# A change to a kernel

A Trainium2 kernel in raw Bass. Each change is traced through the code before it is run; then its result is given, and at the end why.

## The inputs

From the reference program:

~~~python
D_MODEL = 1024
BATCH = 1
SEQ = 1024
DEPTH = 1
DEC_BATCH = 1
DEC_SEQ = 64
PAST_LEN = 2048
CHUNK = 64
Q_BLOCK = 128
EPS = 1e-6
NEG_INF = -1e30
SSM_WIDTH = D_MODEL // 2
SSM_GROUP = 16
SSM_GROUPS = SSM_WIDTH // SSM_GROUP
SSM_STATE = 64
DT_MIN = 0.001
DT_MAX = 0.1
N_HEADS = 8
HEAD_DIM = 64
ATTN_WIDTH = N_HEADS * HEAD_DIM
IDX_HEADS = 8
IDX_DIM = 32
IDX_WEIGHT_SCALE = (IDX_HEADS * IDX_DIM) ** -0.5
TOPK_MAX = 256
N_GROUPS = 4
EXPERTS_PER_GROUP = 4
N_EXPERTS = N_GROUPS * EXPERTS_PER_GROUP
EXPERT_DIM = 256
TOP_K_IN_GROUP = 2
IN_SPLITS = (SSM_WIDTH, ATTN_WIDTH, HEAD_DIM, HEAD_DIM, IDX_HEADS * IDX_DIM, IDX_DIM, IDX_HEADS, D_MODEL, D_MODEL)
IN_WIDTH = sum(IN_SPLITS)
IN_OFFSETS = tuple(int(o) for o in np.cumsum(IN_SPLITS)[:-1])
kernel_name = 'chunk_causal_s5_dsa_hmoe_step'
~~~

The reference program's inputs, by name, type and shape:

~~~text
x_prompt: float32 [1, 1024, 1024]
x_sample: float32 [1, 64, 1024]
cache_k: float32 [1, 1, 2048, 64]
cache_v: float32 [1, 1, 2048, 64]
cache_kidx: float32 [1, 1, 2048, 32]
state_ssm_re: float32 [1, 1, 32, 64]
state_ssm_im: float32 [1, 1, 32, 64]
c_prompt: float32 [1, 1024]
c_sample: float32 [1, 1024]
w_ada: float32 [1, 1024, 6144]
b_ada: float32 [1, 6144]
w_in: float32 [1, 1024, 3496]
ssm_a_re: float32 [1, 32, 64]
ssm_a_im: float32 [1, 32, 64]
ssm_log_dt: float32 [1, 32]
ssm_b_re: float32 [1, 32, 64, 16]
ssm_b_im: float32 [1, 32, 64, 16]
ssm_c_re: float32 [1, 32, 16, 64]
ssm_c_im: float32 [1, 32, 16, 64]
ssm_d: float32 [1, 512]
w_glu: float32 [1, 512, 2048]
q_gain: float32 [1, 64]
k_gain: float32 [1, 64]
kidx_gain: float32 [1, 32]
w_attn_out: float32 [1, 512, 1024]
w_out: float32 [1, 1024, 1024]
w_route_group: float32 [1, 1024, 4]
b_route_group: float32 [1, 4]
w_route_expert: float32 [1, 1024, 16]
b_route_expert: float32 [1, 16]
w_gate: float32 [1, 16, 1024, 256]
w_up: float32 [1, 16, 1024, 256]
w_down: float32 [1, 16, 256, 1024]
~~~

## The kernel

This version passes the check below. Parts that the changes do not touch are left out, as marked.

~~~python
import math
from contextlib import ExitStack
import concourse.bass as bass
from concourse import mybir
F32 = mybir.dt.float32
BF16 = mybir.dt.bfloat16
I32 = mybir.dt.int32
ALU = mybir.AluOpType
ACT = mybir.ActivationFunctionType
AX = mybir.AxisListType
P = 128
D = 1024
KD = D // P
SEQ, DEC = 1024, 64
NT = SEQ + DEC
PT = SEQ // P
TILES = PT + 1
# ... lines 18 to 22 left out
IH, ID = 8, 32
TOPK = 256
G, ST, J = 32, 64, 16
PAIR = G // 2
T = 8
NCH = SEQ // T
SCH = DEC // T
COLS = NCH + 1 + SCH + 1
S0 = NCH + 1
NG, EPG, NE, FD = 4, 4, 16, 256
RING = 3
MAXT = (2 * NT + NE * P) // P
# ... lines 35 to 39 left out
def rows_of(t):
    return P if t < PT else DEC
class Chain:
    def __init__(self, engine, sem):
        self.engine, self.sem, self.n = engine, sem, 0
# ... lines 45 to 50 left out
def constants(nc, m):
    made = m.sem("constants_made")
    with nc.Block() as block:
        @block.gpsimd
        def _(pool):
            step = Chain(pool, made)
            step(nc.gpsimd.memset(m.ident[:, :], 0.0))
            step(nc.gpsimd.affine_select(out=m.ident[:, :], in_=m.ident[:, :], compare_op=ALU.not_equal,
# ... lines 59 to 63 left out
def adaln_and_norm(nc, m, A):
    with ExitStack() as ctx:
        sb = lambda name, shape: ctx.enter_context(nc.sbuf_tensor(name, shape, F32))
# ... lines 67 to 80 left out
        c_in, c_t, c_s, ps, rowc, colt, colc = (m.sem("ad_" + k) for k in (
            "c_loaded", "c_transposed", "c_silu", "psum_ready", "rows_copied", "columns_transposed", "columns_copied"))
# ... lines 83 to 85 left out
        with nc.Block() as block:
            @block.sync
            def _(sp):
                def load_x(t):
                    src = A.x_prompt[0, t * P:(t + 1) * P, :] if t < PT else A.x_sample[0, :, :]
                    sp.dma_start(x[0:rows_of(t), t, :], src).then_inc(x_in[t], 16)
# ... lines 92 to 107 left out
            def _(pe):
                pe.wait_ge(c_in, 48)
                nc.tensor.transpose(m.ps[:, 7, 0:2 * KD], c16[:, :], m.ident[0:2 * KD, 0:2 * KD]).then_inc(c_t, 1)
# ... lines 111 to 118 left out
                for j in range(2 * KD):
                    i = nc.tensor.transpose(m.ps[:, 6, 2 * j:2 * j + 2], row[0:2, j * P:(j + 1) * P], m.ident[0:2, 0:2])
                i.then_inc(colt, 1)
                for t in range(TILES):
                    r = rows_of(t)
# ... lines 124 to 129 left out
                    for k in range(KD):
                        i = nc.tensor.transpose(m.ps[:, 4 + 2 * (t % 2) + k // 4, (k % 4) * P:(k % 4) * P + r],
                                                x[0:r, t, k * P:(k + 1) * P], m.ident[0:r, 0:r])
                    i.then_inc(tr, 1)
            @block.scalar
            def _(act):
# ... lines 136 to 139 left out
                for t in range(TILES):
                    r = rows_of(t)
# ... lines 142 to 149 left out
                for t in range(TILES):
                    r, s = rows_of(t), int(t == PT)
# ... lines 152 to 157 left out
            def _(dve):
# ... lines 159 to 165 left out
                for t in range(TILES):
                    r = rows_of(t)
# ... lines 168 to 175 left out
                for t in range(TILES):
                    r, s = rows_of(t), int(t == PT)
# ... lines 178 to 185 left out
def project(nc, m, A, O):
    with ExitStack() as ctx:
        sb = lambda name, shape: ctx.enter_context(nc.sbuf_tensor(name, shape, F32))
        w, wl = m.pj_w, m.pj_loaded
# ... lines 190 to 206 left out
        with nc.Block() as block:
            @block.sync
            def _(sp):
# ... lines 210 to 212 left out
                for t in range(TILES):
                    r = rows_of(t)
                    sl = slice(t * P, t * P + r)
# ... lines 216 to 233 left out
            def _(pe):
                def transposes(t):
                    r = rows_of(t)
# ... lines 237 to 239 left out
                    for j in range(8):
# ... lines 241 to 243 left out
                        i = nc.tensor.transpose(m.ps[:, 6 + j // 4, (j % 4) * P:(j % 4) * P + r], src, m.ident[0:r, 0:r])
                    i.then_inc(tr, 1)
                pe.wait_ge(gl, 48)
                nc.tensor.transpose(m.ps[0:HD, 7, 0:2], gqr[:, :], m.ident[0:2, 0:2]).then_inc(gqt, 1)
                pe.wait_ge(gqe, 1)
                pe.wait_ge(wl, 48)
                for t in range(TILES):
                    r = rows_of(t)
# ... lines 252 to 270 left out
            def _(act):
                act.wait_ge(gqt, 1)
                nc.scalar.copy(gq[0:HD, :], m.ps[0:HD, 7, 0:1])
                nc.scalar.copy(gq[HD:P, :], m.ps[0:HD, 7, 1:2]).then_inc(gqe, 1)
                for t in range(TILES):
                    r = rows_of(t)
# ... lines 277 to 282 left out
                    nc.scalar.copy(tok[0:r, t % 2, 0:512], m.ps[0:r, b, :])
                    nc.scalar.copy(m.tokqi[0:r, t % 2, :], m.ps[0:r, b + 1, 128:384])
                    nc.scalar.copy(tok[0:r, t % 2, 512:TW], m.ps[0:r, b + 1, 0:RW]).then_inc(tokr, 1)
# ... lines 286 to 294 left out
                    if t < T:
                        i = nc.scalar.copy(m.u[:, :, t, :], src.rearrange("c (g j) -> c g j", j=J))
                    else:
                        i = nc.scalar.copy(m.us[:, :], src)
                    i.then_inc(ue, 1)
            @block.vector
            def _(dve):
                step = Chain(dve, chain)
                def evacuate(t):
                    r = rows_of(t)
                    sl = slice(t * P, t * P + r)
# ... lines 306 to 314 left out
                for t in range(TILES):
                    r = rows_of(t)
# ... lines 317 to 338 left out
                    vd = m.v[:, t, :] if t < PT else m.vs[0:DEC, CB, :]
# ... lines 340 to 361 left out
def ssm_parameters(nc, m, A):
# ... lines 363 to 365 left out
    with ExitStack() as ctx:
        sb = lambda name, shape: ctx.enter_context(nc.sbuf_tensor(name, shape, F32))
        rows = sb("sp_rows", [PAIR, 5, P])
# ... lines 369 to 381 left out
        ld, lc = m.sem("sp_loaded"), m.sem("sp_c_loaded")
# ... lines 383 to 395 left out
        def load_c(engine, j):
            a = (A.ssm_c_re, A.ssm_c_im)[j]
            for q in range(PAIR):
                dst = cin[J * (q % 8):J * (q % 8 + 1), j, q // 8, :].rearrange("j (g p) -> j g p", g=2)
                engine.dma_start(dst, a[2 * q:2 * q + 2].rearrange("g j p -> j g p")).then_inc(lc if j == 0 else lc1, 16)
# ... lines 401 to 404 left out
        with nc.Block() as block:
            @block.sync
            def _(sp):
                for j, a in enumerate((A.ssm_a_re, A.ssm_a_im)):
                    sp.dma_start(rows[:, j, :], a.rearrange("(q g) p -> q (g p)", g=2)).then_inc(ld, 16)
                for j, a in enumerate((A.state_ssm_re, A.state_ssm_im)):
                    sp.dma_start(rows[:, 2 + j, :], a[0].rearrange("(q g) p -> q (g p)", g=2)).then_inc(ld, 16)
                sp.dma_start(ldt[:, :], A.ssm_log_dt.rearrange("(q g) -> q g", g=2)).then_inc(ld, 16)
                for j, a in enumerate((A.ssm_b_re, A.ssm_b_im)):
                    sp.dma_start(b[:, j, :, :], a.rearrange("(q g) p j -> (g p) q j", g=2)).then_inc(lc, 16)
                load_c(sp, 0)
                sp.dma_start(dd[:, :, :].rearrange("j g i -> j (g i)"),
                             A.ssm_d.rearrange("(o n) -> o n", o=1).broadcast_to([J, 512])).then_inc(lc, 16)
# ... lines 418 to 426 left out
            def _(pe):
# ... lines 428 to 437 left out
                def input_matrices(some):
                    for x in some:
# ... lines 440 to 443 left out
                        for y in range(4):
                            n = 4 * x + y
                            i = nc.tensor.transpose(m.ps[:, x % 6, P * y:P * (y + 1)],
                                                    wt[:, n // PAIR, n % PAIR, :, :].rearrange("p t j -> p (t j)"), m.ident[:, :])
# ... lines 448 to 450 left out
                for j in range(5):
                    i = nc.tensor.transpose(m.ps[:, 0, PAIR * j:PAIR * (j + 1)], rows[:, j, :], m.ident[0:PAIR, 0:PAIR])
                i.then_inc(tr, 1)
                mod_chunks(range(1, 4))
                pe.wait_ge(lc, 16 * (3 + PAIR))
                pe.wait_ge(lc1, 16 * PAIR)
                for j in range(4):
                    i = nc.tensor.transpose(m.ps[:, 1, P * j:P * (j + 1)], cin[:, j // 2, j % 2, :], m.ident[:, :])
# ... lines 459 to 466 left out
                for x in range(4):
                    if x == 3:
                        pe.wait_ge(kcp, 2)
                    for g in range(8 * x, 8 * x + 8):
                        h = slice(ST * (g % 2), ST * (g % 2 + 1))
# ... lines 472 to 480 left out
            def _(act):
# ... lines 482 to 493 left out
                for i, j in enumerate(ada):
# ... lines 495 to 497 left out
                    nc.scalar.copy(arow, m.ps[0:2, 6 + i % 2, 0:AC]).then_inc(aev, 1)
# ... lines 499 to 502 left out
            def _(dve):
# ... lines 504 to 507 left out
                v.tensor_copy(rows[:, 4, :].rearrange("q (g p) -> q g p", g=2), bc(ldt[:, :], 2, ST)).then_inc(ldp, 1)
# ... lines 509 to 552 left out
                dve.wait_ge(lc, 16 * (3 + PAIR))
                tv = tmp[:, 0:PAIR * J].rearrange("p (q j) -> p q j", j=J)
                cx.mul(bb[:, 0, :, :], bb[:, 1, :, :], bc(cr, 2, J), bc(ci, 2, J), b[:, 0, :, :], b[:, 1, :, :], tv)
                for q4 in range(4):
                    q = slice(4 * q4, 4 * q4 + 4)
# ... lines 558 to 565 left out
                for q4 in range(4):
                    q = slice(4 * q4, 4 * q4 + 4)
# ... lines 568 to 591 left out
                i = v.tensor_tensor(dd[:, :, :], dd[:, :, :], bc(m.ident[0:J, 0:J], 1, G), ALU.mult)
# ... lines 593 to 604 left out
def ssm_scan(nc, m, A, O):
    GQ, PQ = G // 4, PAIR // 4
    with ExitStack() as ctx:
        sb = lambda name, shape: ctx.enter_context(nc.sbuf_tensor(name, shape, F32))
# ... lines 609 to 622 left out
        with nc.Block() as block:
# ... lines 624 to 637 left out
            def _(pe):
                def inputs(q):
                    if q:
                        pe.wait_ge(zc, q)
                    for g in range(GQ):
                        src = m.u[:, GQ * q + g, :, :].rearrange("c t j -> c (t j)")
                        nc.tensor.transpose(m.ps[:, g // 4, (g % 4) * P:(g % 4 + 1) * P], src, m.ident[:, :])
                    pe.wait_ge(usl[q % 2], 16 * GQ * (q // 2 + 1))
                    for g in range(GQ):
                        i = nc.tensor.transpose(m.ps[:, 2, g * SCH:(g + 1) * SCH], us[q % 2][:, g, :, :].rearrange("c t j -> c (t j)"),
                                                m.ident[0:SCH, 0:SCH])
# ... lines 649 to 658 left out
                def rows(q, bank, r, cu, ch):
                    for n in range(PQ):
# ... lines 661 to 664 left out
                        for c in range(2):
                            for x in range(2):
                                h = slice(ST * x, ST * (x + 1))
# ... lines 668 to 671 left out
                def outputs(q):
# ... lines 673 to 677 left out
                    rows(q, 4, P, 1, 0).then_inc(yp, 1)
                    rows(q, 6, SCH, S0 + 1, S0).then_inc(ysp, 1)
                def transposes(q):
                    pe.wait_ge(ye, q + 1)
                    for t in range(T):
                        nc.tensor.transpose(m.ps[:, 4 + t // 4, (t % 4) * P:(t % 4 + 1) * P], y[q][:, t, :], m.ident[:, :])
                    pe.wait_ge(yse, q + 1)
                    for t in range(T):
                        i = nc.tensor.transpose(m.ps[:, 6, t * SCH:(t + 1) * SCH], ys[:, t, :], m.ident[0:SCH, 0:SCH])
# ... lines 687 to 696 left out
                for j in range(4):
                    i = nc.tensor.transpose(m.ps[0:PAIR, 3, j * P:(j + 1) * P], last[:, j, :], m.ident[:, :])
                i.then_inc(fp, 1)
            @block.scalar
            def _(act):
                def inputs(q):
                    act.wait_ge(up, q + 1)
                    for x in range(2):
                        nc.scalar.copy(uT[:, q % 2, 4 * x:4 * x + 4, 1:NCH + 1], m.ps[:, x, :].rearrange("p (g c) -> p g c", g=4))
                    nc.scalar.copy(uT[:, q % 2, :, S0 + 1:COLS],
# ... lines 707 to 710 left out
                for q in range(4):
# ... lines 712 to 724 left out
                    for x in range(2):
                        nc.scalar.copy(m.zT[:, q, 0:SEQ].rearrange("p (c t) -> p t c", t=T)[:, 4 * x:4 * x + 4, :],
                                       m.ps[:, 4 + x, :].rearrange("p (t c) -> p t c", t=4))
                    nc.scalar.copy(m.zT[:, q, SEQ:NT].rearrange("p (c t) -> p t c", t=T),
                                   m.ps[:, 6, 0:DEC].rearrange("p (t c) -> p t c", t=T)).then_inc(zte, 1)
            @block.vector
            def _(dve):
# ... lines 732 to 739 left out
                for q in range(4):
# ... lines 741 to 743 left out
                    qs = slice(PQ * q, PQ * (q + 1))
# ... lines 745 to 775 left out
SC_W = SC_SAMPLE + PAST + DEC
MK_COL = {t: P * sum(j + 1 for j in range(t)) for t in range(PT)}
MK_SAMPLE = P * sum(j + 1 for j in range(PT))
MK_W = MK_SAMPLE + PAST + DEC
def keys_of(t):
    return (P * (t + 1), MK_COL[t]) if t < PT else (PAST + DEC, MK_SAMPLE)
def pieces(n, size=1024):
    return [(k, min(size, n - k)) for k in range(0, n, size)]
def index_scores(nc, m, A):
# ... lines 785 to 787 left out
    units = [(i, t, k, w) for i, t in enumerate(tiles) for k, w in pieces(PAST + DEC if t == PT else P * (t + 1))]
    steps = [(i, t, k, w, h) for i, t, k, w in units for h in range(IH // 2 if t == PT else IH)]
    with ExitStack() as ctx:
        sb = lambda name, shape: ctx.enter_context(nc.sbuf_tensor(name, shape, F32))
# ... lines 792 to 795 left out
        other = sb("ix_other_half", [DEC, PAST + DEC])
        ps, rl, acc, qr, zero, wsl, ol = (m.sem("ix_" + n) for n in (
            "psum", "relu", "added", "queries_ready", "zeroed", "w_sample_loaded", "other_loaded"))
# ... lines 799 to 803 left out
        before = [next(n for n, s in enumerate(steps) if s[0] == i) for i in range(len(tiles))]
        with nc.Block() as block:
            @block.sync
            def _(sp):
# ... lines 808 to 811 left out
                for x in range(2):
                    sp.dma_start(ws[DEC * x:DEC * (x + 1), :], m.wi[0:DEC, PT, IH // 2 * x:IH // 2 * (x + 1)]).then_inc(wsl, 16)
                sp.wait_ge(acc, before[at + 1])
                sp.dma_start(other[:, :], m.sc[DEC:P, SC_SAMPLE:SC_SAMPLE + PAST + DEC]).then_inc(ol, 16)
            @block.gpsimd
            def _(pool):
# ... lines 818 to 820 left out
                for i, t in enumerate(tiles):
# ... lines 822 to 830 left out
                    for x in range(4):
                        rows = slice(ID * x, ID * (x + 1))
                        if t == PT:
                            j = nc.gpsimd.tensor_copy(qs[rows, x, :].rearrange("p (a n) -> p a n", a=2), m.qiT[rows, :, SEQ:NT])
                        else:
                            j = nc.gpsimd.tensor_copy(qz[rows, i % 2, x:IH:4, :], m.qiT[rows, :, t * P:(t + 1) * P])
                    j.then_inc(qr, 1)
            @block.tensor
            def _(pe):
                def cached_keys():
                    pe.wait_ge(dup, 2)
                    for g in range(2 * CB // 4):
                        if g >= 4:
                            pe.wait_ge(ev, g - 3)
                        for j in range(4):
                            b = (g % 4) * 4 + j
                            src = (kk, ki4)[g // 4][:, b, :, :].rearrange("p a d -> p (a d)")
                            i = nc.tensor.transpose(m.ps[:, g % 4, j * P:(j + 1) * P], src, m.ident[:, :])
# ... lines 849 to 872 left out
            def _(dve):
                nc.vector.tensor_copy(m.kTs[:, PAST:], m.kT[:, SEQ:NT])
                nc.vector.tensor_copy(m.kiTs[:, PAST:], m.kiT[:, SEQ:NT]).then_inc(kd, 1)
                for n, (_, t, k0, w, h) in enumerate(steps):
# ... lines 877 to 892 left out
                    if t < PT and h == IH - 1:
                        nc.vector.memset(m.sc[0:DEC, c + w - DEC:c + w], NEG)
                dve.wait_ge(ol, 16)
                total = m.sc[0:DEC, SC_SAMPLE:SC_SAMPLE + PAST + DEC]
                nc.vector.tensor_tensor(total, total, other[:, :], ALU.add)
SPANS = ((0, 384), (384, 352), (736, 352))
def select_keys_and_gates(nc, m, A):
    GB, GA, GG, GV = range(4)
    NB = 2
# ... lines 902 to 906 left out
    lists = [(P, SC_COL[t], P * (t + 1), MK_COL[t]) for t in SEL] + [(DEC, SC_SAMPLE, PAST + DEC, MK_SAMPLE)]
    with ExitStack() as ctx:
        sb = lambda name, shape, dt=F32: ctx.enter_context(nc.sbuf_tensor(name, shape, dt))
# ... lines 910 to 916 left out
        hits = sb("tk_hits", [P, PAST + DEC], BF16)
        eq = sb("tk_eq", [P, PAST + DEC])
        pre = sb("tk_pre", [P, PAST + DEC])
# ... lines 920 to 926 left out
        wl, st = ([m.sem(f"gt_{n}{i}") for i in range(2)] for n in ("w_loaded", "stored"))
        m.gates_stored = st[1]
        ql = m.sem("gt_q_loaded")
        ps, ev, pc = m.sem("gt_psum"), m.sem("gt_from_psum"), m.sem("gt_pool_chain")
        with nc.Block() as block:
            @block.sync
            def _(sp):
                def load(c):
                    for _, at, n, src, off, _ in parts:
                        sp.dma_start(w[:, c % NB, at:at + n, :], src[:, :, off + c * P:off + (c + 1) * P]).then_inc(wl[c % NB], 16)
# ... lines 937 to 939 left out
                for c in range(KD):
# ... lines 941 to 943 left out
                    if c == KD - 1:
                        sp.wait_ge(done, 1)
                        sp.dma_start(m.mask[DEC:P, MK_SAMPLE:MK_W], m.mask[0:DEC, MK_SAMPLE:MK_W]).then_inc(dup, 16)
# ... lines 947 to 954 left out
            def _(pe):
                for u, (c, lo, n) in enumerate(units):
                    if u % 3 == 0:
                        pe.wait_ge(wl[c % NB], 64 * (c // NB + 1))
# ... lines 959 to 967 left out
            def _(act):
                for u, (c, lo, n) in enumerate(units):
# ... lines 970 to 977 left out
                    nc.scalar.copy(gv[:, u % 2, 0:n], m.ps[:, (4 * u + GV) % 8, 0:n]).then_inc(ev, 1)
# ... lines 979 to 988 left out
            def _(dve):
# ... lines 990 to 1028 left out
                for t in range(2):
                    c = MK_COL[t] + P * (t + 1)
                    i = v.memset(m.mask[0:DEC, c - DEC:c], NEG)
# ... lines 1032 to 1035 left out
def attention(nc, m, A):
# ... lines 1037 to 1046 left out
    HALF = (PAST + DEC) // 2
    with ExitStack() as ctx:
        sb = lambda name, shape, dt=F32: ctx.enter_context(nc.sbuf_tensor(name, shape, dt))
# ... lines 1050 to 1064 left out
        with nc.Block() as block:
            @block.tensor
            def _(pe):
                def scores(u):
# ... lines 1069 to 1081 left out
                    for b, (k, x) in enumerate(pieces(keys_of(t)[0], 512)):
                        for h in range(2):
                            half = slice(HD * h, HD * (h + 1))
# ... lines 1085 to 1088 left out
                def transposes(u):
                    pe.wait_ge(er, u + 1)
                    for g, bs in enumerate(groups[u]):
# ... lines 1092 to 1094 left out
                        for i, (h, k, x) in enumerate(bs):
                            a = nc.tensor.transpose(m.ps[0:x, 4 + n % 2, i * P:(i + 1) * P], row(u, h)[:, k:k + x], m.ident[:, :])
                        a.then_inc(tp, 1)
                def values(u):
# ... lines 1099 to 1104 left out
                    src, r = (m.v, P) if t < PT else (m.vs, DEC)
                    for b, (k, n) in enumerate(keys):
                        for x in range(2):
                            mov = pT[0:n, u % 2, x * len(keys) + b, :] if t < PT else pT[0:n, u % 2, b, DEC * x:DEC * (x + 1)]
# ... lines 1109 to 1111 left out
                def reciprocals(p):
# ... lines 1113 to 1115 left out
                    for h in range(H):
                        j, half = h // 2, slice(HD * (h % 2), HD * (h % 2 + 1))
                        if order[p] < PT:
                            i = nc.tensor.matmul(m.ps[half, 7, j * P:(j + 1) * P], rs[:, p, h:h + 1].broadcast_to([P, HD]),
                                                 m.ident[:, :], start=True, stop=True)
                        else:
                            i = nc.tensor.matmul(m.ps[half, 7, j * DEC:(j + 1) * DEC], rs[half, p, j:j + 1].broadcast_to([HD, HD]),
                                                 m.ident[half, half], start=True, stop=True)
# ... lines 1124 to 1138 left out
            def _(dve):
# ... lines 1140 to 1173 left out
                def normalise(p):
                    t, r = order[p], rows_of(order[p])
# ... lines 1176 to 1181 left out
                for x in range(2):
                    half = slice(HD * x, HD * (x + 1))
                    v.tensor_copy(qb[half, :, DEC * x:DEC * (x + 1)], m.attnT[half, :, SEQ:NT]).then_inc(qz, 1)
# ... lines 1185 to 1197 left out
            def _(act):
# ... lines 1199 to 1207 left out
                def copies(u):
                    if u >= 2:
                        act.wait_ge(pv, u - 1)
                    for g, bs in enumerate(groups[u]):
                        n = g_at[u] + g
                        if n % 2 == 0:
                            act.wait_ge(tp, n + 1)
                            x = bs[-1][2]
                            nc.scalar.copy(pT[0:x, u % 2, 4 * g:4 * g + len(bs), :].rearrange("p b n -> p (b n)"),
                                           m.ps[0:x, 4, 0:len(bs) * P]).then_inc(tea, 1)
                def reciprocals(p):
                    n = 4 * rows_of(order[p])
                    act.wait_ge(rt, p + 1)
                    if p:
                        act.wait_ge(oc, p)
                    nc.scalar.copy(rT[:, 0:n], m.ps[:, 7, 0:n]).then_inc(rtc, 1)
                exponentials(0)
                for u in range(NU + 1):
                    if u < NU:
                        copies(u)
                    if u + 1 < NU:
                        exponentials(u + 1)
                    if u and units[u - 1][2] == H // 2 - 1:
                        reciprocals(units[u - 1][0])
            @block.sync
            def _(sp):
                wo = A.w_out.rearrange("(k p) n -> p k n", p=P)
                for k in range(KD):
                    sp.dma_start(m.wout[:, k, :], wo[:, k, :]).then_inc(wol, 16)
                load_mod_rows(m, sp, m.modA, (2, 4), wol)
                sp.wait_ge(wol, 16 * KD + 64)
                sp.wait_ge(m.gates_stored, 32 * KD // 2)
def merge(nc, m, A):
    NB = 3
    units = [(c, lo, n) for c in range(KD) for lo, n in SPANS]
    with ExitStack() as ctx:
        sb = lambda name, shape: ctx.enter_context(nc.sbuf_tensor(name, shape, F32))
        w = sb("mg_w", [P, 4, D])
        gb = sb("mg_gb", [P, NB, NT])
        tt = sb("mg_t", [P, 2, 512])
        wl, gl = m.sem("mg_w_loaded"), [m.sem(f"mg_gate_loaded{i}") for i in range(NB)]
        ps, dv, mbl = m.sem("mg_psum"), m.sem("mg_dve_chain"), m.sem("mg_mod_loaded")
        with nc.Block() as block:
            @block.sync
            def _(sp):
                sp.dma_start(w[:, :, :], A.w_attn_out.rearrange("(k p) n -> p k n", p=P)).then_inc(wl, 16)
                for c in range(KD):
                    if c >= NB:
                        sp.wait_ge(dv, 6 * (c - NB + 1))
                    sp.dma_start(gb[:, c % NB, :], m.gb_dram[:, c, :]).then_inc(gl[c % NB], 16)
                    sp.dma_start(m.mergedT[:, c, :], m.left_dram[:, c, :]).then_inc(gl[c % NB], 16)
                load_mod_rows(m, sp, m.shift2, (3,), mbl)
                sp.wait_ge(mbl, 32)
            @block.tensor
            def _(pe):
                pe.wait_ge(wl, 16)
                for u, (c, lo, n) in enumerate(units):
                    if u >= 8:
                        pe.wait_ge(dv, 2 * (u - 8) + 1)
                    for k in range(4):
                        i = nc.tensor.matmul(m.ps[:, u % 8, 0:n], w[:, k, c * P:(c + 1) * P], m.attnT[:, k, lo:lo + n],
                                             start=k == 0, stop=k == 3)
                    i.then_inc(ps, 1)
            @block.vector
            def _(dve):
                step = Chain(dve, dv)
                v = nc.vector
                for u, (c, lo, n) in enumerate(units):
                    t, out = tt[:, u % 2, 0:n], m.mergedT[:, c, lo:lo + n]
                    if u % 3 == 0:
                        dve.wait_ge(gl[c % NB], 32 * (c // NB + 1))
                    dve.wait_ge(ps, u + 1)
                    step(v.tensor_tensor(t, m.ps[:, u % 8, 0:n], gb[:, c % NB, lo:lo + n], ALU.mult))
                    step(v.tensor_tensor(out, t, out, ALU.add))
def load_mod_rows(m, engine, dst, first, sem):
    for i, j in enumerate(first):
        for s in range(2):
            engine.dma_start(dst[:, i, s, :], m.mod_dram[s:s + 1, j * D:(j + 1) * D].broadcast_to([P, D])).then_inc(sem, 16)
def output_projection(nc, m, A):
    with ExitStack() as ctx:
        sb = lambda name, shape: ctx.enter_context(nc.sbuf_tensor(name, shape, F32))
        x = sb("op_x", [P, 2, D])
        xa = sb("op_xa", [P, 2, D])
# ... lines 1291 to 1304 stand in the diff
        with nc.Block() as block:
# ... lines 1306 to 1312 stand in the diff
                        if t >= 2:
                            sp.wait_ge(pa, t - 1)
                        src = A.x_prompt[0, t * P:(t + 1) * P, :] if t < PT else A.x_sample[0, :, :]
                        sp.dma_start(x[0:r, t % 2, :], src).then_inc(xl[t % 2], 16)
                    if t:
                        u = t - 1
                        r = rows_of(u)
                        sp.wait_ge(pa, u + 1)
                        sp.dma_start(m.x1_dram[u * P:u * P + r, :], xa[0:r, u % 2, :]).then_inc(x1s[u % 2], 16)
                        sp.wait_ge(hr, u + 1)
                        sp.dma_start(m.h2_dram[u * P:u * P + r, :], h2[0:r, u % 2, :]).then_inc(h2s[u % 2], 16)
                load_mod_rows(m, sp, m.gate2, (5,), g2l)
                sp.wait_ge(g2l, 32)
                for i in range(2):
                    sp.wait_ge(x1s[i], 16 * ((TILES + 1 - i) // 2))
                    sp.wait_ge(h2s[i], 16 * ((TILES + 1 - i) // 2))
            @block.tensor
            def _(pe):
                def main(t):
# ... lines 1332 to 1341 stand in the diff
                    pe.wait_ge(hr, t + 1)
                    if t:
                        pe.wait_ge(te, t)
                    for k in range(KD):
                        i = nc.tensor.transpose(m.ps[:, 4 + k // 4, (k % 4) * P:(k % 4) * P + r],
                                                h2[0:r, t % 2, k * P:(k + 1) * P], m.ident[0:r, 0:r])
                    i.then_inc(tp, 1)
# ... lines 1349 to 1368 stand in the diff
                    r = rows_of(t)
                    pool.wait_ge(dm, t + 1)
                    pool.wait_ge(xl[t % 2], 16 * (t // 2 + 1))
                    nc.gpsimd.tensor_tensor(xa[0:r, t % 2, :], xa[0:r, t % 2, :], x[0:r, t % 2, :], ALU.add).then_inc(pa, 1)
                    pool.wait_ge(hm, t + 1)
                    nc.gpsimd.tensor_tensor(h2[0:r, t % 2, :], h2[0:r, t % 2, :], sh2[0:r, int(t == PT), :],
# ... lines 1375 to 1380 stand in the diff
                    if t:
                        act.wait_ge(sqr, t)
                    nc.scalar.activation(sq[0:r, :], xa[0:r, t % 2, :], ACT.Square, accum_out=st[0:r, t, 0:1]).then_inc(sqr, 1)
                    act.wait_ge(msr, t + 1)
# ... lines 1385 to 1393 stand in the diff
                def gated(t):
                    r = rows_of(t)
                    dve.wait_ge(pm, t + 1)
# ... lines 1397 to 1412 stand in the diff
                    dve.wait_ge(sqr, t + 1)
                    v.tensor_scalar(st[0:r, t, 1:2], st[0:r, t, 0:1], 1.0 / D, EPS, ALU.mult, ALU.add).then_inc(msr, 1)
                    dve.wait_ge(rtr, t + 1)
                    v.reciprocal(st[0:r, t, 3:4], st[0:r, t, 2:3]).then_inc(rcp, 1)
                    dve.wait_ge(rcp, t + 1)
                    if t >= 2:
                        dve.wait_ge(tp, t - 1)
# ... lines 1420 to 1427 stand in the diff
    w = [x.rearrange("o (k p) n -> p (o k) n", p=P) for x in (A.w_gate[e:e + 1], A.w_up[e:e + 1], A.w_down[e:e + 1])]
    engine.dma_start(m.wgu[:, s, :, 0:FD], w[0]).then_inc(m.wl[s], 16)
    engine.dma_start(m.wgu[:, s, :, FD:2 * FD], w[1]).then_inc(m.wl[s], 16)
    engine.dma_start(m.wd[:, s, :, :], w[2]).then_inc(m.wl[s], 16)
def routing(nc, m, A):
    with ExitStack() as ctx:
        sb = lambda name, shape, dt=F32: ctx.enter_context(nc.sbuf_tensor(name, shape, dt))
        bias = sb("rt_bias", [P, NG + NE])
        s4 = sb("rt_s4", [P, 8, TILES, 4])
        s16 = sb("rt_s16", [P, 4, TILES, NG, EPG])
        s1 = sb("rt_s1", [P, 12, TILES])
        base = sb("rt_base", [P, TILES + 1, NE])
        tot = sb("rt_tot", [P, TILES, NE])
        ex = sb("rt_experts", [P, 4, NE])
        exi = sb("rt_experts_int", [P, 2, NE], I32)
        te = sb("rt_te", [P, 4, MAXT])
        cmp = sb("rt_cmp", [P, MAXT, NE])
        iota = sb("rt_iota", [P, P], I32)
        toki = sb("rt_token_int", [P, 3, TILES], I32)
        tok = sb("rt_token", [P, 3, TILES])
        at = sb("rt_at", [P, 2, 2 * TILES], I32)
        place = sb("rt_place", [P, 2 * TILES, P])
        what = sb("rt_what", [P, 2 * TILES, 3, MAXT])
        spare = sb("rt_spare", [P, MAXT], I32)
        none = sb("rt_none", [P, MAXT])
        bl, io, chain, ex1, ex2, ea, mr, pp, oh, tp = (m.sem("rt_" + n) for n in (
            "bias_loaded", "iotas", "dve_chain", "exp_group", "exp_expert", "exps", "choices_ready", "psum",
            "one_hots_ready", "table_psum"))
        ohg, e1, e2, oh1, oh2, gl = (s4[:, j] for j in range(6))
        gm, gs, v1, v2, dd, aa, den = (s1[:, j, :] for j in range(7))
        free = s1[:, 9, :]
        with nc.Block() as block:
            @block.sync
            def _(sp):
                sp.dma_start(bias[:, 0:NG], A.b_route_group.broadcast_to([P, NG])).then_inc(bl, 16)
                sp.dma_start(bias[:, NG:], A.b_route_expert.broadcast_to([P, NE])).then_inc(bl, 16)
                for e in range(RING):
                    load_expert(nc, sp, m, A, e)
            @block.gpsimd
            def _(pool):
                nc.gpsimd.iota(iota[:, :], [[1, P]], base=0, channel_multiplier=0).then_inc(io, 1)
                nc.gpsimd.iota(toki[:, 0, :], [[P, TILES]], base=0, channel_multiplier=1).then_inc(io, 1)
                nc.gpsimd.iota(toki[:, 1:3, :], [[NT, 2], [P, TILES]], base=1, channel_multiplier=1).then_inc(io, 1)
                nc.gpsimd.iota(spare[:, :], [[P, MAXT]], base=2 * NT + 1, channel_multiplier=1).then_inc(io, 1)
            @block.scalar
            def _(act):
                act.wait_ge(ex1, 1)
                nc.scalar.activation(e1, gl, ACT.Exp).then_inc(ea, 1)
                act.wait_ge(ex2, 1)
                nc.scalar.activation(aa, dd, ACT.Exp).then_inc(ea, 1)
            @block.tensor
            def _(pe):
                pe.wait_ge(mr, 1)
                mm = s16[:, 2].rearrange("p t g j -> p (t g j)")
                nc.tensor.matmul(m.ps[:, 0, 0:TILES * NE], m.tri[:, :], mm, start=True, stop=True)
                nc.tensor.matmul(m.ps[:, 1, 0:TILES * NE], m.ones[:, :], mm, start=True, stop=True).then_inc(pp, 1)
                pe.wait_ge(oh, 1)
                for j in range(2 * TILES):
                    r = rows_of(j % TILES)
                    i = nc.tensor.matmul(m.ps[:, 2, 0:3 * MAXT], place[0:r, j, :],
                                         what[0:r, j, :, :].rearrange("p a n -> p (a n)"),
                                         start=j == 0, stop=j == 2 * TILES - 1)
                i.then_inc(tp, 1)
            @block.vector
            def _(dve):
                v = nc.vector
                step = Chain(dve, chain)
                tt, ts = v.tensor_tensor, v.tensor_scalar
                def first_of_highest(values, highest, oh):
                    step(v.tensor_reduce(highest, values, AX.X, ALU.max))
                    step(tt(oh, values, bc(highest, 2, 4), ALU.is_equal))
                    step(ts(free, oh[:, :, 0], -1.0, 1.0, ALU.mult, ALU.add))
                    for j in range(1, 4):
                        step(tt(oh[:, :, j], oh[:, :, j], free, ALU.mult))
                        step(tt(free, free, oh[:, :, j], ALU.subtract))
                lg = m.logits
                dve.wait_ge(bl, 32)
                step(tt(lg[:, :, :], lg[:, :, :], bc(bias[:, :], 1, TILES), ALU.add))
                groups = lg[:, :, 0:NG]
                first_of_highest(groups, gm, ohg)
                tt(gl, groups, bc(gm, 2, 4), ALU.subtract).then_inc(ex1, 1)
                prod = s16[:, 0]
                step(tt(prod, lg[:, :, NG:].rearrange("p t (g j) -> p t g j", g=NG), bc(ohg, 3, EPG), ALU.mult))
# ... lines 1511 to 1515 left out
                for c, one in enumerate((oh1, oh2)):
                    step(tt(s16[:, c], bc(ohg, 3, EPG), bc(one, 2, NG), ALU.mult))
                    step(v.memset(s16[DEC:P, c, PT, :, :], 0.0))
# ... lines 1519 to 1528 left out
                step(v.tensor_copy(tot[:, :, :].rearrange("p t e -> p (t e)"), m.ps[:, 1, 0:TILES * NE]))
# ... lines 1530 to 1536 left out
                step(v.tensor_tensor_scan(done, m.ones[:, 0:NE], tiles, 0.0, ALU.mult, ALU.add))
# ... lines 1538 to 1540 left out
                step(tt(tot[:, :, :].rearrange("p t e -> p (t e)"), tot[:, :, :].rearrange("p t e -> p (t e)"),
                        m.ps[:, 0, 0:TILES * NE], ALU.add))
# ... lines 1543 to 1550 left out
                for c in range(2):
                    mine = slice(c * TILES, (c + 1) * TILES)
# ... lines 1553 to 1556 left out
                step(tt(cmp[:, :, :], bc(iota[:, 0:MAXT], 2, NE), bc(done, 1, MAXT), ALU.is_ge))
                step(v.tensor_reduce(te[:, 0, :], cmp[:, :, :], AX.X, ALU.add))
                step(ts(te[:, 0, :], te[:, 0, :], float(NE - 1), None, ALU.min))
# ... lines 1560 to 1566 left out
                step(ts(m.loops[:, 0:1], exi[:, 1, NE - 1:NE], 1, None, ALU.logical_shift_right))
# ... lines 1568 to 1571 left out
                rows = m.by_slot[:, 1, 0:MAXT]
                step(ts(none[:, :], rows, 0.0, None, ALU.is_equal))
                step(tt(none[:, :], none[:, :], spare[:, :], ALU.mult))
                step(v.scalar_tensor_tensor(rows, rows, -1.0, none[:, :], ALU.add, ALU.add))
def experts(nc, m, A):
    LOOPS = (-(-2 * NT // P) + 1) // 2, MAXT // 2
    with ExitStack() as ctx:
        sb = lambda name, shape, dt=F32: ctx.enter_context(nc.sbuf_tensor(name, shape, dt))
# ... lines 1580 to 1601 left out
        def run(engine, body, before=None, after=None):
# ... lines 1603 to 1616 left out
        with nc.Block() as block:
            @block.sync
            def _(sp):
                def weights_here(e):
                    sp.wait_ge(m.wl[e % RING], 48 * (e // RING + 1))
                    sp.sem_inc(here, 1)
                weights_here(0)
                for t in range(TILES):
                    sp.dma_start(m.x1[t][0:rows_of(t), :], m.x1_dram[t * P:t * P + rows_of(t), :]).then_inc(m.x1l, 16)
                for e in range(RING, NE):
# ... lines 1627 to 1630 left out
                for e in range(NE - RING + 1, NE):
# ... lines 1632 to 1674 left out
            def _(pe):
                def transposes(i, b):
                    n = 2 * i + b
                    pe.wait_ge(gl[b], 16 * i + 16)
                    for x in range(2):
                        wait(pe, (xed, xea)[x], n)
                        for k in range(4):
                            j = nc.tensor.transpose(m.ps[:, x, P * k:P * (k + 1)],
                                                    xg[:, b, P * (4 * x + k):P * (4 * x + k + 1)], m.ident[:, :])
# ... lines 1684 to 1686 left out
                def gate_up(i, b):
                    n = 2 * i + b
                    at = place(n)
                    ready = pe.value_load(m.tile_ready[0:1, bass.ds(n, 1)], min_val=1, max_val=NE)
# ... lines 1691 to 1699 left out
                def hidden_transposes(i, b):
# ... lines 1701 to 1703 left out
                    for f in range(2):
                        j = nc.tensor.transpose(m.ps[:, 6, P * f:P * (f + 1)], hid[:, b, P * f:P * (f + 1)], m.ident[:, :])
# ... lines 1706 to 1726 left out
            def _(act):
                def xts(i, b):
                    act.wait_ge(tp, 2 * (2 * i + b) + 2)
                    nc.scalar.copy(xT[:, b, 4:8, :].rearrange("p k n -> p (k n)"), m.ps[:, 1, :]).then_inc(xea, 1)
# ... lines 1731 to 1735 left out
                def rows(i, b):
                    wait(act, ys[b], 16 * i)
                    act.wait_ge(dn, 2 * i + b + 1)
                    nc.scalar.copy(yo[:, b, 0:512], m.ps[:, 4, :]).then_inc(yea, 1)
                def body(i):
                    for b in range(2):
                        silu(i, b)
                        previous(rows, i, b)
                        xts(i + 1, b)
                run(act, body, lambda: (xts(0, 0), xts(0, 1)), lambda last: rows(last, 1))
            @block.vector
            def _(dve):
# ... lines 1748 to 1763 left out
                def rows(i, b):
# ... lines 1765 to 1767 left out
                def body(i):
                    for b in range(2):
                        hidden(i, b)
                        previous(rows, i, b)
                        hidden_copy(i, b)
                        xts(i + 1, b)
                run(dve, body, lambda: (xts(0, 0), xts(0, 1)), lambda last: rows(last, 1))
def combine(nc, m, O):
    with ExitStack() as ctx:
        sb = lambda name, shape: ctx.enter_context(nc.sbuf_tensor(name, shape, F32))
        NB = 5
# ... lines 1779 to 1781 left out
        with nc.Block() as block:
            @block.vector
            def _(dve):
# ... lines 1785 to 1787 left out
                for t in range(TILES):
                    r, b = rows_of(t), t % NB
# ... lines 1790 to 1795 left out
            def _(act):
                for t in range(TILES):
                    r, b = rows_of(t), t % NB
# ... lines 1799 to 1803 left out
            def _(sp):
                for t in range(TILES):
                    sp.wait_ge(orr, t + 1)
                    dst = O.y_prompt[0, t * P:(t + 1) * P, :] if t < PT else O.y_sample[0, :, :]
                    sp.dma_start(dst, y[0:rows_of(t), t % NB, 0, :]).then_inc(os_[t % NB], 16)
# ... lines 1809 to 1817 left out
def program(nc, A, O):
# ... lines 1819 to 1821 left out
    m.sem = lambda name: new_semaphore(nc, m, name)
    with ctx:
        def sb(name, shape, dt=F32):
            return ctx.enter_context(nc.sbuf_tensor(name, shape, dt))
        m.ps = ctx.enter_context(nc.psum_tensor("ps", [P, 8, 512], F32))
        m.ident = sb("ident", [P, P])
# ... lines 1828 to 1848 left out
        m.us_dram = nc.dram_tensor("us_dram", [DEC, 512], F32, kind="Internal").ap()
        with nc.sbuf_tensor("u", [P, G, T, J], F32) as m.u, nc.sbuf_tensor("us", [DEC, 512], F32) as m.us:
# ... lines 1851 to 1867 left out
        with ExitStack() as at:
            asb = lambda name, shape, dt=F32: at.enter_context(nc.sbuf_tensor(name, shape, dt))
            m.mask = asb("mask", [P, MK_W], BF16)
            m.kTs = asb("kTs", [P, PAST + DEC])
            with nc.sbuf_tensor("sc", [P, SC_W], F32) as m.sc:
                with nc.sbuf_tensor("kiTs", [P, PAST + DEC], F32) as m.kiTs:
# ... lines 1874 to 1877 left out
            m.wout = flat(m.hT)[:, 0:KD * D].rearrange("p (k n) -> p k n", k=KD)
# ... lines 1879 to 1881 left out
        m.logits = sb("logits", [P, TILES, NG + NE])
        m.gate2 = flat(m.attnT)[:, 0:2 * D].rearrange("p (a s n) -> p a s n", a=1, s=2)
        with nc.sbuf_tensor("mergedT", [P, KD, NT], F32) as m.mergedT, nc.sbuf_tensor("shift2", [P, 1, 2, D], F32) as m.shift2:
# ... lines 1885 to 1891 left out
        m.expert_done = sb("expert_done", [P, NE], I32)
        m.loops = sb("loops", [P, 2], I32)
        with nc.sbuf_tensor("ex_wgu", [P, RING, KD, 2 * FD], F32) as m.wgu, nc.sbuf_tensor("ex_wd", [P, RING, 2, D], F32) as m.wd:
            m.x1 = [flat(m.hT)[:, t * D:(t + 1) * D] for t in range(PT)] + [flat(m.zT)[:, 0:D]]
            m.x1l = m.sem("x1_loaded")
            m.wl = [m.sem(f"ex_weights_loaded{i}") for i in range(RING)]
# ... lines 1898 to 1900 left out
_INS = ['x_prompt', 'x_sample', 'cache_k', 'cache_v', 'cache_kidx', 'state_ssm_re', 'state_ssm_im',
        'c_prompt', 'c_sample', 'w_ada', 'b_ada', 'w_in', 'ssm_a_re', 'ssm_a_im', 'ssm_log_dt',
        'ssm_b_re', 'ssm_b_im', 'ssm_c_re', 'ssm_c_im', 'ssm_d', 'w_glu', 'q_gain', 'k_gain', 'kidx_gain',
        'w_attn_out', 'w_out', 'w_route_group', 'b_route_group', 'w_route_expert', 'b_route_expert',
        'w_gate', 'w_up', 'w_down']
_LAYERED = {n for n in _INS if n.startswith(('w_', 'cache', 'state', 'ssm'))}
_OUTS = [('y_prompt', (1, SEQ, D)), ('y_sample', (1, DEC, D)),
         ('k_prompt', (1, 1, SEQ, HD)), ('v_prompt', (1, 1, SEQ, HD)), ('kidx_prompt', (1, 1, SEQ, ID)),
         ('ssm_re_prompt', (1, 1, G, ST)), ('ssm_im_prompt', (1, 1, G, ST)),
         ('k_sample', (1, 1, DEC, HD)), ('v_sample', (1, 1, DEC, HD)), ('kidx_sample', (1, 1, DEC, ID)),
# ... lines 1911 to 1929 left out
~~~

## The check

Each version is built for the chip and then run in the instruction-level simulator with its race detector on. The run must end, and the outputs must be finite and agree with the reference within bounds. A version can fail by a data race, a semaphore race, a deadlock, NaN or inf, wrong values, a read of memory that it has not written, or a refusal by the build. The simulator fills memory that was never written with NaN and refuses most reads of bytes that still belong to an earlier tile.

## Change 1, to the kernel above

~~~diff
--- before.py
+++ after.py
@@ -1291,14 +1291,16 @@
         h2 = sb("op_h2", [P, 2, D])
         sq = sb("op_sq", [P, D])
         h2T = sb("op_h2T", [P, 2, KD, P])
-        wr = sb("op_wr", [P, KD, NG + NE])
+        wr = sb("op_wr", [P, KD, 32])
+        fold = sb("op_fold", [P, NG + NE])
+        lT = sb("op_logitsT", [P, 2, P])
         st = sb("op_st", [P, TILES, 4])
         wl, xl = m.sem("op_w_loaded"), [m.sem(f"op_x_loaded{i}") for i in range(2)]
         x1s, h2s = ([m.sem(f"op_{n}_stored{i}") for i in range(2)] for n in ("x1", "h2"))
         pm, dm, pa, sqr, msr, rtr, rcp, hm, hr, tp, te, rp, re, one = (m.sem("op_" + n) for n in (
             "psum", "gated", "x1_ready", "squared", "mean", "root", "recip", "h2_scaled", "h2_ready",
             "transposed", "h2T_ready", "router_psum", "logits", "scale_ready"))
-        g2l = m.sem("op_gate2_loaded")
+        g2l, lp, lc = m.sem("op_gate2_loaded"), m.sem("op_logitsT_psum"), m.sem("op_logitsT_copied")
         g1 = m.modA[:, 0, :, :]
         sc2 = m.modA[:, 1, :, :]
         sh2 = m.shift2[:, 0, :, :]
@@ -1306,7 +1308,7 @@
             @block.sync
             def _(sp):
                 sp.dma_start(wr[:, :, 0:NG], A.w_route_group.rearrange("(k p) n -> p k n", p=P)).then_inc(wl, 16)
-                sp.dma_start(wr[:, :, NG:], A.w_route_expert.rearrange("(k p) n -> p k n", p=P)).then_inc(wl, 16)
+                sp.dma_start(wr[:, :, NG:NG + NE], A.w_route_expert.rearrange("(k p) n -> p k n", p=P)).then_inc(wl, 16)
                 for t in range(TILES + 1):
                     if t < TILES:
                         r = rows_of(t)
@@ -1332,10 +1334,10 @@
                     r = rows_of(t)
                     if t >= 2:
                         pe.wait_ge(dm, t - 1)
-                    for n in range(2):
-                        for k in range(KD):
-                            i = nc.tensor.matmul(m.ps[0:r, 2 * (t % 2) + n, :], m.mergedT[:, k, t * P:t * P + r],
-                                                 m.wout[:, k, n * 512:(n + 1) * 512], start=k == 0, stop=k == KD - 1)
+                    for n, k in ((n, k) for n in range(2) for k in range(KD)) if t < PT else ((n, k) for k in range(KD) for n in range(2)):
+                        rows = slice(0, P) if t < PT else slice(DEC * n, DEC * (n + 1))
+                        i = nc.tensor.matmul(m.ps[rows, 2 * (t % 2) + n, :], m.mergedT[:, k, t * P:t * P + r],
+                                             m.wout[:, k, n * 512:(n + 1) * 512], start=k == 0, stop=k == KD - 1)
                     i.then_inc(pm, 1)
                 def transposes(t):
                     r = rows_of(t)
@@ -1349,20 +1351,31 @@
                 def route(t):
                     r = rows_of(t)
                     pe.wait_ge(te, t + 1)
-                    if t >= 2:
-                        pe.wait_ge(re, t - 1)
+                    if t:
+                        pe.wait_ge(lc, t)
                     for k in range(KD):
-                        i = nc.tensor.matmul(m.ps[0:r, 6 + t % 2, 0:NG + NE], h2T[:, t % 2, k, 0:r], wr[:, k, :],
-                                             start=k == 0, stop=k == KD - 1)
-                    i.then_inc(rp, 1)
+                        c = 32 * (k % 4)
+                        i = nc.tensor.matmul(m.ps[c:c + 32, 6, 0:r], wr[:, k, :], h2T[:, t % 2, k, 0:r],
+                                             start=k < 4, stop=k >= 4)
+                    i.then_inc(lp, 1)
+                def folded(t):
+                    r = rows_of(t)
+                    pe.wait_ge(lc, t + 1)
+                    if t:
+                        pe.wait_ge(re, t)
+                    nc.tensor.matmul(m.ps[0:r, 7, 0:NG + NE], lT[:, t % 2, 0:r], fold[:, :],
+                                     start=True, stop=True).then_inc(rp, 1)
                 pe.wait_ge(wl, 32)
-                for t in range(TILES + 2):
+                pe.wait_ge(one, 4)
+                for t in range(TILES + 3):
                     if t < TILES:
                         main(t)
                     if 1 <= t <= TILES:
                         transposes(t - 1)
-                    if t >= 2:
+                    if 2 <= t <= TILES + 1:
                         route(t - 2)
+                    if t >= 3:
+                        folded(t - 3)
             @block.gpsimd
             def _(pool):
                 for t in range(TILES):
@@ -1375,6 +1388,11 @@
                                             ALU.add).then_inc(hr, 1)
             @block.scalar
             def _(act):
+                def logitsT(t):
+                    act.wait_ge(lp, t + 1)
+                    if t >= 2:
+                        act.wait_ge(rp, t - 1)
+                    nc.scalar.copy(lT[:, t % 2, 0:rows_of(t)], m.ps[:, 6, 0:rows_of(t)]).then_inc(lc, 1)
                 for t in range(TILES):
                     r = rows_of(t)
                     act.wait_ge(pa, t + 1)
@@ -1385,9 +1403,12 @@
                     nc.scalar.activation(st[0:r, t, 2:3], st[0:r, t, 1:2], ACT.Sqrt).then_inc(rtr, 1)
                     act.wait_ge(tp, t + 1)
                     if t >= 2:
-                        act.wait_ge(rp, t - 1)
+                        act.wait_ge(lp, t - 1)
                     nc.scalar.copy(h2T[:, t % 2, :, 0:r].rearrange("p (b k) r -> p b k r", b=2),
                                    m.ps[:, 4:6, :].rearrange("p b (k r) -> p b k r", r=P)[:, :, :, 0:r]).then_inc(te, 1)
+                    if t:
+                        logitsT(t - 1)
+                logitsT(PT)
             @block.vector
             def _(dve):
                 v = nc.vector
@@ -1397,16 +1418,31 @@
                     if t >= 2:
                         dve.wait_ge(x1s[t % 2], 16 * (t // 2))
                         dve.wait_ge(hm, t - 1)
-                    v.tensor_tensor(xa[0:r, t % 2, :].rearrange("p (b n) -> p b n", b=2),
-                                    m.ps[0:r, 2 * (t % 2):2 * (t % 2) + 2, :],
-                                    g1[0:r, int(t == PT), :].rearrange("p (b n) -> p b n", b=2), ALU.mult).then_inc(dm, 1)
+                    if t < PT:
+                        i = v.tensor_tensor(xa[:, t % 2, :].rearrange("p (b n) -> p b n", b=2),
+                                            m.ps[:, 2 * (t % 2):2 * (t % 2) + 2, :],
+                                            g1[:, 0, :].rearrange("p (b n) -> p b n", b=2), ALU.mult)
+                    else:
+                        for n in range(2):
+                            rows, cols = slice(DEC * n, DEC * (n + 1)), slice(512 * n, 512 * (n + 1))
+                            i = v.tensor_tensor(xa[0:DEC, t % 2, cols], m.ps[rows, 2 * (t % 2) + n, :], g1[rows, 1, cols], ALU.mult)
+                    i.then_inc(dm, 1)
                 def logits(t):
                     dve.wait_ge(rp, t + 1)
                     r = rows_of(t)
-                    v.tensor_copy(m.logits[0:r, t, :], m.ps[0:r, 6 + t % 2, 0:NG + NE]).then_inc(re, 1)
+                    v.tensor_copy(m.logits[0:r, t, :], m.ps[0:r, 7, 0:NG + NE]).then_inc(re, 1)
                 v.tensor_scalar(sc2, sc2, 1.0, None, ALU.add).then_inc(one, 1)
+                v.memset(wr[:, :, NG + NE:], 0.0)
+                v.tensor_tensor(fold[:, :], m.ident[:, 0:NG + NE], m.ident[:, 32:32 + NG + NE], ALU.add).then_inc(one, 1)
+                dve.wait_ge(one, 2)
+                for c in (64, 96):
+                    i = v.tensor_tensor(fold[:, :], fold[:, :], m.ident[:, c:c + NG + NE], ALU.add)
+                    if c == 64:
+                        i.then_inc(one, 1)
+                        dve.wait_ge(one, 3)
+                i.then_inc(one, 1)
                 v.memset(m.logits[:, :, :], 0.0).then_inc(one, 1)
-                dve.wait_ge(one, 2)
+                dve.wait_ge(one, 5)
                 for t in range(TILES):
                     r = rows_of(t)
                     gated(t)
@@ -1420,8 +1456,9 @@
                         dve.wait_ge(h2s[t % 2], 16 * (t // 2))
                     v.scalar_tensor_tensor(h2[0:r, t % 2, :], xa[0:r, t % 2, :], st[0:r, t, 3:4], sc2[0:r, int(t == PT), :],
                                            ALU.mult, ALU.mult).then_inc(hm, 1)
-                    if t:
-                        logits(t - 1)
+                    if t >= 2:
+                        logits(t - 2)
+                logits(PT - 1)
                 logits(PT)
 def load_expert(nc, engine, m, A, e):
     s = e % RING
~~~

### Trace

1. The diff, in order:
   - Buffers: `wr` widens to `[P, KD, 32]`. New are `fold` `[P, 20]` and `lT` `[P, 2, P]`.
   - Semaphores: `lp` and `lc` are new.
   - Sync: the expert load now ends at column `NG + NE` = 20.
   - PE `main`: for t = 8 the outputs go to partitions 0:64 of bank 0 and 64:128 of bank 1, k outermost.
   - PE `route`: four 32-partition strips of bank 6, signalling `lp`. New `folded` writes bank 7 and signals `rp`. The loop grows to `TILES + 3`, with a wait on `one` >= 4.
   - ACT: new `logitsT`; the h2T slot guard moves from `rp` to `lp`.
   - DVE: `gated` splits for t = 8; `logits` reads bank 7; the setup fills the `wr` padding and `fold`; `logits` lags by two tiles.

2. Are the `wr` and `fold` bytes all written before PE reads them? The DMAs cover columns 0:4 and 4:20, and `v.memset(wr[:, :, NG + NE:], 0.0)` covers 20:32, so the writers are disjoint. PE waits for `wl` >= 32 and `one` >= 4. Increments of `one`, all from DVE: `sc2` gives 1, the first fold add 2, the c = 64 add 3, the c = 96 add 4, the logits memset 5. The padding memset has no increment, but it precedes the add that gives 2 on a strict FIFO engine, and three further increments with two waits follow before 4. Each read of `fold` follows a wait on its previous writer (2, then 3). The count closes.

3. Does `fold` hold the right matrix? It sums identity columns 0:20, 32:52, 64:84 and 96:116, so fold[p, n] is 1 exactly where p mod 32 = n, for n < 20. Rows with p mod 32 >= 20 are zero, and the matching strip rows are zero products of padded `wr`.

4. Is the split router product right? For k = 0..7, c is 0, 32, 64, 96, 0, 32, 64, 96. Stationary is `wr[:, k, :]` (128 by 32), moving is h2T (128 by r), output is 32 by r at partitions c:c+32. `start=k < 4` opens each strip once and k = 4..7 add to it. Four groups are open in one bank; would one start clear another? The Trainium skill's PSUM page says the zero region is the bank by the 32-partition quadrants written, and that groups in different quadrants are independent. Each strip is exactly one quadrant, and start partitions 0/32/64/96 are legal column tiles. Different column tiles may access one bank together, and K is 128 throughout, so no row tiles differ. Then `lT.T @ fold` sums the strips into [r, 20], which is the old product in another summation order, all in fp32.

5. Does the `lp` increment on k = 7 cover k = 4, 5, 6? The TensorE page states MATMULs start and complete in program order, even across concurrent tiles. It does.

6. `main` at t = 8: n = 0 writes `m.ps[0:64, 0, :]`, n = 1 writes `m.ps[64:128, 1, :]`, each [64, 512], with a stationary of 64 columns. The interleaved groups are in different banks. Last issued is k = 7, n = 1, which carries `pm`. The conditional expression picks one of two parenthesised generators, valid Python. The guard `dm` >= 7 covers gated(6), the previous reader of banks 0 and 1.

7. `gated` at t = 8, n = 1: inputs `m.ps[64:128, 1, :]` and `g1[64:128, 1, 512:1024]`, output `xa[0:64, 0, 512:1024]`. Is `g1` meaningful on partitions 64:128? `load_mod_rows` broadcasts the row to all P partitions, so yes. One input is PSUM and one SBUF, on the same partitions, so the two-SBUF-input hang rule does not apply. Shifting a half between input and output partitions is an ordinary start-address difference; both starts are quadrant aligned. `dm` sits on the second write, behind the first in FIFO order.

8. Slot reuse:
   - Bank 6: route(t) waits `lc` >= t, so logitsT(t-1) has read.
   - Bank 7: folded(t) waits `re` >= t, so logits(t-1) has read; logits(t) waits `rp` >= t+1.
   - `lT`: logitsT(t) for t >= 2 waits `rp` >= t-1, so folded(t-2) is done with the slot.
   - h2T: the copy for t waits `lp` >= t-1, so route(t-2) is done. `folded` does not read h2T, so the weaker guard suffices.
   - For t = 8 only columns 0:64 of bank 6 are written, read and copied; folded uses 0:64 of `lT`. No unwritten byte is read.
   Every PE/ACT and PE/DVE pair on banks 6 and 7 is ordered, so no bank collision.

9. Deadlock, first trips. PE iteration 2 runs main(2), transposes(1), route(0), needing `te` >= 1 from ACT trip 0. ACT trip 1 then waits `tp` >= 2, given in PE iteration 2, copies, and logitsT(0) waits `lp` >= 1, from that same iteration. PE iteration 3: main(3) needs `dm` >= 2; transposes(2) needs `hr` >= 3, whose `hm` is from DVE trip 2 before its logits call; route(1) needs `te` >= 2 and `lc` >= 1; folded(0) needs `lc` >= 1. DVE trip 2 ends in logits(0), needing `rp` >= 1, from folded(0). All producers precede.

10. A middle trip, t = 5: DVE logits(3) needs folded(3) in PE iteration 6. Before it there come main(6) (`dm` >= 5), transposes(5) (`hr` >= 6, whose `hm` is already issued), route(4) (`te` >= 5, `lc` >= 4 from ACT trip 4), and folded(3) itself (`lc` >= 4, `re` >= 3 from DVE trip 4). ACT trip 5 logitsT(4) needs `lp` >= 5 from route(4) and `rp` >= 3 from folded(2) in iteration 5. No cycle.

11. The tail: iteration 9 has transposes(8), route(7), folded(6). ACT trip 8 gets `tp` 9 and `lp` 8, giving `te` 9 and `lc` 8. Iteration 10 has route(8), folded(7) with `re` >= 7 from logits(6) in DVE trip 8. logitsT(8) gets `lp` 9 and `rp` 7. Iteration 11 has folded(8), `lc` 9 and `re` 8. DVE logits(7) and logits(8) receive `rp` 8 and 9. Nine logits calls: 0..6 in the loop, then 7 and 8.

12. Space grows by 384 + 80 + 1024 = 1488 bytes per partition; the left-out allocations prevent a total, and the growth is small. Two more semaphores pass through `new_semaphore`, whose body is left out.

13. Nothing followed reaches a failure. The riskiest new access is the set of four open groups in bank 6, closed by `m.ps[c:c + 32, 6, 0:r]` keeping each in its own quadrant; next is the shifted read in `gated`, closed by the `broadcast_to([P, D])` load. The forecast is that the check is met, with a small residue for a builder rule on tile starts and for routing ties.

Verdict before the run: it passes the check (chance of passing: 88 in 100).

### Result

The version passed the check. It also gave the right result on a Trainium2 chip.

## Why change 1 passed

A near version failed with a data race:

~~~text
PsumBankConflict: PSUM bank conflict (core 0): DVE READ(ps) and the earlier PE WRITE(ps) both use PSUM bank 6, partitions 0-31, and nothing orders them: the earlier instruction is PE instruction #3115 and engine DVE is only synchronized with PE instructions through #3110.
Prior Instruction I-7369 :  PE Matmult out=[dt.float32@ps_set+3072:[[4096, 32], [1, 64]]] in=[dt.float32@op_h2T_set+512:[[2048, 128], [1, 64]], dt.float32@op_wr_set+128:[[256, 128], [1, 32]]] start_tensor_calc=False stop_tensor_calc=True tile_size=(128, 32) tile_position=(0, 0) 
[cut]
~~~

From that version to this one:

~~~diff
--- before.py
+++ after.py
@@ -1352,9 +1352,9 @@
                     r = rows_of(t)
                     pe.wait_ge(te, t + 1)
-                    if t >= 2:
-                        pe.wait_ge(lc, t - 1)
+                    if t:
+                        pe.wait_ge(lc, t)
                     for k in range(KD):
                         c = 32 * (k % 4)
-                        i = nc.tensor.matmul(m.ps[c:c + 32, 6 + t % 2, 0:r], wr[:, k, :], h2T[:, t % 2, k, 0:r],
+                        i = nc.tensor.matmul(m.ps[c:c + 32, 6, 0:r], wr[:, k, :], h2T[:, t % 2, k, 0:r],
                                              start=k < 4, stop=k >= 4)
                     i.then_inc(lp, 1)
@@ -1362,7 +1362,7 @@
                     r = rows_of(t)
                     pe.wait_ge(lc, t + 1)
-                    if t >= 2:
-                        pe.wait_ge(re, t - 1)
-                    nc.tensor.matmul(m.ps[0:r, 6 + t % 2, P:P + NG + NE], lT[:, t % 2, 0:r], fold[:, :],
+                    if t:
+                        pe.wait_ge(re, t)
+                    nc.tensor.matmul(m.ps[0:r, 7, 0:NG + NE], lT[:, t % 2, 0:r], fold[:, :],
                                      start=True, stop=True).then_inc(rp, 1)
                 pe.wait_ge(wl, 32)
@@ -1393,5 +1393,5 @@
                     if t >= 2:
                         act.wait_ge(rp, t - 1)
-                    nc.scalar.copy(lT[:, t % 2, 0:rows_of(t)], m.ps[:, 6 + t % 2, 0:rows_of(t)]).then_inc(lc, 1)
+                    nc.scalar.copy(lT[:, t % 2, 0:rows_of(t)], m.ps[:, 6, 0:rows_of(t)]).then_inc(lc, 1)
                 for t in range(TILES):
                     r = rows_of(t)
@@ -1431,5 +1431,5 @@
                     dve.wait_ge(rp, t + 1)
                     r = rows_of(t)
-                    v.tensor_copy(m.logits[0:r, t, :], m.ps[0:r, 6 + t % 2, P:P + NG + NE]).then_inc(re, 1)
+                    v.tensor_copy(m.logits[0:r, t, :], m.ps[0:r, 7, 0:NG + NE]).then_inc(re, 1)
                 v.tensor_scalar(sc2, sc2, 1.0, None, ALU.add).then_inc(one, 1)
                 v.memset(wr[:, :, NG + NE:], 0.0)
~~~

The easiest place to break is the bank shared by the router strips and the folded logits. The near version put both in bank `6 + t % 2`. Its route(t) guarded that bank only with `pe.wait_ge(lc, t - 1)`, which shows that ACT has copied the strips of tile t-2. It had no wait of its own for DVE's logits(t-2), which reads the same bank. Up to t = 7, transposes(t+1), earlier in the same PE iteration, waits for `hr` of tile t+1, which DVE lets through only after logits(t-2). For t = 8 there is no transposes(9), so nothing orders route(8) after logits(6).

The message fits. The offset `ps_set+3072` is 6 × 512, so bank 6. The 64 columns mean tile 8, and `op_h2T_set+512` with `op_wr_set+128` means k = 4. The DVE read is likely logits(6), whose `rp` comes from folded(6). If #3110 is that matmul, #3115 is the fifth of route(8), k = 4. Disjoint columns do not help: the PSUM page of the Trainium skill counts collisions by bank and quadrant.

This version writes and copies strips only in bank 6, and route(t) waits `pe.wait_ge(lc, t)`. DVE reads logits only from bank 7, and folded(t) waits `pe.wait_ge(re, t)`. Each bank has one reading engine, and the wait for that reader precedes the next write. The kernel before change 1 had a single product per bank, and `pe.wait_ge(re, t - 1)` protected it.

The trace in hindsight. The forecast was right. Step 8 decided it: it pairs bank 6 with `lc` and bank 7 with `re`, and closes the hazard the near version met. Step 13 ranks the four open groups as the riskiest access, while the near run failed on the bank shared with DVE.

Step 2 is false in "three further increments with two waits follow before 4": after the padding memset only two increments, to 2 and to 3, precede the one that gives 4. The conclusion holds.

The result settles the doubts about tile starts, routing ties and the partition-shifted `xa` write of step 7, for this build and these inputs. Step 12 rested on left-out allocations and the body of `new_semaphore`.

To carry over. When a change adds a second PSUM product with a different reader engine, check for each bank that the next PE write waits for every engine that reads it, even where the columns are disjoint.
